# A change to a kernel

A Trainium2 kernel in raw Bass. Each change is traced through the code before it is run; then its result is given, and at the end why.

## The inputs

From the reference program:

~~~python
D_MODEL = 1024
BATCH = 1
SEQ = 1024
DEPTH = 2
DEC_BATCH = 8
DEC_SEQ = 4
PAST_LEN = 4096
PAGE_SIZE = 128
N_EVEN = (DEPTH + 1) // 2
N_ODD = DEPTH // 2
D_A = D_MODEL // 2
CONV_A = 3
D_B = D_MODEL // 2
B_HEADS = 8
B_HEAD_DIM = D_B // B_HEADS
CONV_B = 4
LRU_C = 8.0
D_C = D_MODEL // 2
CONV_C = 31
MLA_HEADS = 8
QK_NOPE = 64
QK_ROPE = 32
V_DIM = D_MODEL // (2 * MLA_HEADS)
Q_RANK = 3 * D_MODEL // 8
KV_RANK = D_MODEL // 4
ROPE_THETA = 10000.0
ATTN_SCALE = (QK_NOPE + QK_ROPE) ** -0.5
Q_BLOCK = 128
N_EXPERTS = 16
N_GROUPS = 4
EXPERTS_PER_GROUP = N_EXPERTS // N_GROUPS
TOP_K = 2
D_EXPERT = D_MODEL // 2
MOE_BLOCK = 128
ALPHA = (2 * DEPTH) ** 0.25
BETA = (8 * DEPTH) ** -0.25
EVEN_IN = 3 * D_A + 2 * D_B
ODD_IN = 2 * D_C + Q_RANK + KV_RANK + QK_ROPE
MIX_OUT_EVEN = D_A + D_B
MIX_OUT_ODD = D_C + MLA_HEADS * V_DIM
kernel_name = 'hybrid_conv_rglru_conformer_mla_moe_step'
~~~

The reference program's inputs, by name, type and shape:

~~~text
x_prompt: float32 [1, 1024, 1024]
x_sample: float32 [8, 4, 1024]
state_conv_a: float32 [1, 8, 2, 512]
state_conv_b: float32 [1, 8, 3, 512]
state_rglru_h: float32 [1, 8, 512]
state_conv_c: float32 [1, 8, 30, 512]
cache_ckv: float32 [320, 1, 128, 256]
cache_kpe: float32 [320, 1, 128, 32]
page_table: int32 [8, 32]
w_in_even: float32 [1, 1024, 2560]
conv_a_w: float32 [1, 3, 512]
conv_b_w: float32 [1, 4, 512]
conv_b_b: float32 [1, 512]
lru_wa: float32 [1, 8, 64, 64]
lru_ba: float32 [1, 512]
lru_wx: float32 [1, 8, 64, 64]
lru_bx: float32 [1, 512]
lru_lambda: float32 [1, 512]
w_out_even: float32 [1, 1024, 1024]
w_in_odd: float32 [1, 1024, 1696]
conv_c_w: float32 [1, 31, 512]
conv_c_b: float32 [1, 512]
ln_c_g: float32 [1, 512]
ln_c_b: float32 [1, 512]
q_norm_g: float32 [1, 384]
w_q_b: float32 [1, 384, 768]
kv_norm_g: float32 [1, 256]
w_uk: float32 [1, 256, 8, 64]
w_uv: float32 [1, 256, 8, 64]
w_out_odd: float32 [1, 1024, 1024]
ln_mix_g: float32 [2, 1024]
ln_mix_b: float32 [2, 1024]
ln_ffn_g: float32 [2, 1024]
ln_ffn_b: float32 [2, 1024]
w_router: float32 [1024, 16]
b_router: float32 [16]
w_exp_in: float32 [2, 16, 1024, 1024]
w_exp_out: float32 [2, 16, 512, 1024]
~~~

## The kernel

This version passes the check below. Parts that the changes do not touch are left out, as marked.

~~~python
# ... lines 1 to 4 stand in the diff
from concourse.alu_op_type import AluOpType as ALU
F32 = mybir.dt.float32
I32 = mybir.dt.int32
U32 = mybir.dt.uint32
ACT = mybir.ActivationFunctionType
AX = mybir.AxisListType
P = 128
D = 1024
KD = D // P
PROMPT, SEQS, STEP = 1024, 8, 4
SAMPLE = SEQS * STEP
TOK = PROMPT + SAMPLE
NT = 9
TOKP = NT * P
ORDER = [0, 1, 2, 3, 4, 5, 8, 6, 7]
SMALL = ORDER.index(8)
# ... lines 21 to 23 left out
ALPHA = 4.0 ** 0.25
EXPERTS, GROUPS, PER_GROUP = 16, 4, 4
F_EXP = 512
# ... lines 27 to 33 stand in the diff
QS = HEADS * STEP
Q_RANK, KV_RANK = 384, 256
SCALE = float(QK) ** -0.5
PAGE, PAST = 128, 4096
# ... lines 38 to 41 left out
CONV_C = 31
# ... lines 43 to 49 stand in the diff
    def __call__(self, ins):
# ... lines 51 to 62 left out
def build(nc, io):
    ctx = contextlib.ExitStack()
    with ctx:
        sems = {}
        def sem(name):
            if name not in sems:
                sems[name] = ctx.enter_context(nc.semaphore(name))
            return sems[name]
        def keep(name, shape, dt=F32):
            return ctx.enter_context(nc.sbuf_tensor(name, shape, dt))
        def phase(stack):
            return lambda name, shape, dt=F32: stack.enter_context(nc.sbuf_tensor(name, shape, dt))
        PS = ctx.enter_context(nc.psum_tensor("PS", [P, 8, 512], F32))
        xT = keep("xT", [P, KD, TOKP])
        yT = keep("yT", [P, KD, TOKP])
        cst = keep("cst", [P, C_N])
        ident, ones, tri = cst[:, C_ID:C_ID + P], cst[:, C_ONE:C_ONE + P], cst[:, C_TRI:C_TRI + P]
# ... lines 80 to 82 left out
        gate = keep("gate", [P, NT, 2])
        dest = keep("dest", [P, NT, 2], I32)
        plan = keep("plan", [P, 3 * EXPERTS + 3], I32)
        stat = keep("stat", [P, 2, 6])
# ... lines 87 to 93 stand in the diff
        with contextlib.ExitStack() as st:
# ... lines 95 to 107 left out
        sb = phase(odd)
# ... lines 109 to 172 left out
        with contextlib.ExitStack() as st:
# ... lines 174 to 176 left out
            xres, xn = xrn[:, 0:3, :], xrn[:, 3:6, :]
# ... lines 178 to 183 left out
            sroot = sb("sroot", [P, 1])
# ... lines 185 to 187 left out
            rk = [sb(f"rk{n}", [P, NT, 1]) for n in range(5)]
# ... lines 189 to 217 stand in the diff
        def smp(x):
            return x[:, PROMPT:TOK].rearrange("p (b t) -> p b t", t=STEP)
        def mul_add(out, x, scalar, acc):
            return nc.vector.scalar_tensor_tensor(out, x, scalar, acc, ALU.mult, ALU.add)
        TT = nc.vector.tensor_tensor
        TS = nc.vector.tensor_scalar
# ... lines 224 to 247 left out
            sp.dma_start(cst[:], io["cst"]).then_inc(sem("in_const"), 16)
# ... lines 249 to 252 left out
        def pe_even(pe):
# ... lines 254 to 257 left out
            with pe.Fori(0, 4) as g:
                for p in range(5):
# ... lines 260 to 263 left out
                            pe.wait_ge(sem("lru_out"), g * 6 + q + 1)
# ... lines 265 to 268 left out
                    for c in range(NC):
# ... lines 270 to 272 left out
                        pe.wait_ge(sem("z_out"), g * 15 + n + 1)
# ... lines 274 to 277 left out
                                                   start=(k == 0), stop=(k == KD - 1))
# ... lines 279 to 286 stand in the diff
            def take(g, p, c, dst, fn, src=None):
                ins = AC(dst, PS[:, (3 * p + c) % 5, 0:CW] if src is None else src, fn)
                ins.then_inc(sem("z_out"), 1)
# ... lines 290 to 298 left out
                act.wait_ge(sem("z_out"), g * 15 + 5 + 3)
# ... lines 300 to 313 left out
                       bias=evp[:, g, k:k + 1]).then_inc(sem("lru_out"), 1)
                act.wait_ge(sem("lru_out"), g * 6 + 3 + 6)
# ... lines 316 to 324 left out
        def dve_even(dve, D):
            nc.vector.memset(lruw[:, :, :], 0.0).then_inc(sem("even_prep"), 1)
            D(nc.vector.memset(lng, 0.0))
            dve.sem_inc(sem("even_prep"), 1)
# ... lines 329 to 335 stand in the diff
            TT(s8[:, 0, :], s8[:, 2, :], lam, ALU.max).then_inc(sem("even_prep"), 1)
# ... lines 337 to 359 left out
                dve.wait_ge(sem("z_out"), g * 15 + 5 + 9)
# ... lines 361 to 374 left out
                dve.wait_ge(sem("z_out"), g * 15 + 5 + 12)
# ... lines 376 to 383 left out
        def pool_even(pool, G):
# ... lines 385 to 393 stand in the diff
                G(CP(evo[:, g, 2:18].rearrange("p (b t) -> p b t", t=2), cas[:, :, STEP:STEP + 2]))
                G(CP(evo[:, g, 18:21], cbp[:, PROMPT:PROMPT + 3]))
                G(CP(evo[:, g, 21:45].rearrange("p (b t) -> p b t", t=3), cbs[:, :, STEP:STEP + 3]))
# ... lines 397 to 402 stand in the diff
            return bass.ds(ORDER[t] * P, P)
        def load_wo(sp, l):
            wout = io["w_out_even" if l == 0 else "w_out_odd"].rearrange("(k p) n -> p k n", p=P)
            for n in range(2):
                sp.dma_start(wo[:, :, n * 512:(n + 1) * 512], wout[:, :, n * 512:(n + 1) * 512]).then_inc(sem("in_wo"), 16)
        def load_ln(sp, name, l):
            sp.dma_start(lng, io[name + "_g"][l, :].partition_broadcast(P)).then_inc(sem("n_in_w"), 16)
# ... lines 410 to 437 stand in the diff
            for k in range(KD):
                ins = nc.tensor.transpose(PS[:, 4 + k // 4, k % 4 * P:k % 4 * P + P], src[:, k * P:(k + 1) * P], ident)
            ins.then_inc(sem("n_tp"), 1)
# ... lines 441 to 447 left out
        def pe_mix(pe, l):
            def turn(t):
                pe.wait_ge(sem("n_ln"), 18 * l + t + 1)
                pe.wait_ge(sem("n_tpo"), 1 + 18 * l + t)
                pe_transpose(xn[:, t % 3, :])
            def route_partial(t):
                pe.wait_ge(sem("n_tpo"), 1 + 18 * l + t + 1)
# ... lines 455 to 460 left out
                pe.wait_ge(sem("m_lg"), 1 + 9 * l + t)
# ... lines 462 to 491 left out
                pe.wait_ge(sem("z_out"), 5 + 60)
# ... lines 493 to 533 left out
            route(NT - 2)
# ... lines 535 to 543 stand in the diff
                    root(act, 18 * l + t)
                if t == SMALL - 1:
                    act.wait_ge(sem("m_part"), l + 1)
                    bank = mix_bank(SMALL)
                    nc.scalar.activation(held.rearrange("p (a b) -> p a b", a=2), PS[:, bank:bank + 2, :], ACT.Copy).then_inc(sem("m_held"), 1)
                if t == NT - 1:
                    act.wait_ge(sem("m_lg"), 1 + 9 * l + t)
                    nc.scalar.activation(rt[0][:, EARLY:t, :], logits[:, EARLY:t, :], ACT.Sigmoid).then_inc(sem("r_sig"), 1)
                act.wait_ge(sem("n_tp"), 18 * l + t + 1)
                part(act)
                nc.scalar.activation(xts[:, :, :].rearrange("p (a b) c -> p a (b c)", a=2), PS[:, 4:6, :], ACT.Copy).then_inc(sem("n_tpo"), 1)
# ... lines 555 to 558 left out
                nc.scalar.activation(lgp, PS[:, 6, 0:P], ACT.Copy).then_inc(sem("m_lp"), 1)
                act.wait_ge(sem("m_rm"), 9 * l + t + 1)
                part(act)
                nc.scalar.activation(logits[:, t, :], PS[:, 7, 0:EXPERTS], ACT.Copy).then_inc(sem("m_lg"), 1)
# ... lines 563 to 569 stand in the diff
            part(dve)
            nc.vector.bn_aggr(mv[:, :], stat[:, :, :].rearrange("p a b -> p (a b)")).then_inc(sem("n_var"), 1)
        def dve_mix(dve, D, l):
            if l == 0:
                dve.sem_inc(sem("m_ps"), 2)
            dve.wait_ge(sem("in_const"), 48)
            dve.wait_ge(sem("n_in_w"), 64 * l + 32)
            for t in range(NT):
# ... lines 578 to 584 stand in the diff
                nc.vector.scalar_tensor_tensor(halves(sx[:, :]), halves(xres[:, s, :]), ALPHA, PS[:, bank:bank + 2, :], ALU.mult, ALU.add
                                               ).then_inc(sem("m_ps"), 1)
# ... lines 587 to 593 stand in the diff
                D(nc.vector.scalar_tensor_tensor(xn[:, s, :], sx[:, :], mv[:, 0:1], lng, ALU.subtract, ALU.mult))
                dve.wait_ge(sem("n_sd"), 18 * l + t + 1)
                D(nc.vector.reciprocal(rstd[:, :], sd[:, :]))
                nc.vector.scalar_tensor_tensor(xn[:, s, :], xn[:, s, :], rstd[:, :], lnb, ALU.mult, ALU.add).then_inc(sem("n_ln"), 1)
        def wide(x, n):
            return x.unsqueeze(len(x.shape)).broadcast_to(list(x.shape) + [n])
        def dve_route(dve, D, l, part_of):
            sc, sel, m, eq, oh1, oh2, A, pos, tmp = rt
# ... lines 602 to 644 left out
            D(nc.vector.tensor_tensor_scan(upto, mask, chosen, 0.0, ALU.mult, ALU.add))
# ... lines 646 to 658 stand in the diff
            D(nc.vector.tensor_copy(dest[:, :, :].rearrange("p t k -> p (t k)"), destf[:, :]))
# ... lines 660 to 667 stand in the diff
            D(TS(plan[:, EXPERTS:2 * EXPERTS], starts[:, :], 1.0 / GR, None, ALU.mult))
# ... lines 669 to 674 left out
            D(mul_add(odd1[:, 2:3], odd1[:, 1:2], -2.0, odd1[:, 0:1]))
# ... lines 676 to 695 stand in the diff
            upto = cum[:, 0:NT, :].rearrange("p t e -> p (t e)").rearrange("p (e t) -> p t e", t=NT)
# ... lines 697 to 699 left out
# ... lines 700 to 710 stand in the diff
            return eng.value_load(plan[0:1, 3 * EXPERTS:3 * EXPERTS + 1], min_val=TOK // GR, max_val=MAX_GR // 2)
        def rounds_of(eng):
            at = 3 * EXPERTS + 1
            return eng.value_load(plan[0:1, at:at + 1], min_val=1, max_val=(MAX_GR // 2 - 2) // 2), eng.value_load(plan[0:1, at + 1:at + 2], min_val=1, max_val=2)
        def total_of(eng):
            return eng.value_load(plan[0:1, 3 * EXPERTS - 1:3 * EXPERTS], min_val=2 * TOK // GR, max_val=MAX_GR)
        def load_w1(sp, e, s):
            w1d = io["w_exp_in"].rearrange("(e k p) n -> p e k n", p=P, k=KD)
            for h in range(2):
                sp.dma_start(w1[s][:, h * 4:h * 4 + 4, :], w1d[:, e, h * 4:h * 4 + 4, :]).then_inc(sem(f"e_in_w1_{s}"), 16)
        def load_w2(sp, e, s):
            w2d = io["w_exp_out"].rearrange("(e k p) n -> p e k n", p=P, k=F_EXP // P)
            sp.dma_start(w2[s], w2d[:, e, :, :]).then_inc(sem(f"e_in_w2_{s}"), 16)
# ... lines 724 to 756 stand in the diff
            def up(s, g):
                pe.wait_ge(sem(u + "xtb"), g + (2 + 1))
# ... lines 759 to 767 left out
                pe.wait_ge(sem(u + "y_out"), g + 1)
# ... lines 769 to 775 left out
            for e in range(EXPERTS):
                s, turn = e % 3, e // 3
                per = 5 if s else 6
# ... lines 779 to 784 stand in the diff
                pe.wait_ge(sem(f"e_in_w2_{s}"), 16 * per * l + turn * 16 + 16)
# ... lines 786 to 793 left out
        def act_experts(act, l):
            u = f"e{l}_"
            act.wait_ge(sem("r_plan"), l + 1)
            pairs = pairs_of(act)
# ... lines 798 to 821 stand in the diff
            dve.sem_inc(sem(u + "ht"), 1)
            dve.wait_ge(sem("r_plan"), l + 1)
            def turn_x(i, n):
                dve.wait_ge(sem(u + f"gx{n}"), i * 16 + 16)
                dve.wait_ge(sem(u + "up"), i * 2 + (n + 1))
                nc.vector.transpose(xtb[:, :, :].rearrange("p k t -> p (k t)"), gx[n]).then_inc(sem(u + "xtb"), 1)
# ... lines 828 to 831 left out
            def turn_h(g, back=0):
                dve.wait_ge(sem(u + "h"), g + (2 - back))
                dve.wait_ge(sem(u + "down"), g + (1 - back))
                nc.vector.transpose(ht[:, :, :].rearrange("p k t -> p (k t)"), hb[:, :]).then_inc(sem(u + "ht"), 1)
# ... lines 836 to 842 stand in the diff
                    gate_up(i * 2 + n + 1)
                    turn_h(i * 2 + n + 1)
                    take_y(i, n, 2 * b + n, earlier)
            turn_x(0, 0)
# ... lines 847 to 852 stand in the diff
# ... lines 853 to 865 left out
        def load_w4(sp, m):
            n, col, width = BLOCKS[m]
# ... lines 868 to 971 stand in the diff
                sp.dma_start(dst, src).then_inc(sem("in_odd"), 16)
            for name, dst in (("wqp", wqp), ("wqs", wqs)):
                sp.dma_start(dst[:], io[name].rearrange("(k p) n -> p k n", p=P)).then_inc(sem("in_attn_w"), 16)
# ... lines 975 to 979 left out
            pe.wait_ge(sem("n_tpo"), 1 + 2 * NT)
# ... lines 981 to 1161 left out
            def turn(u, u0):
                pe.wait_ge(sem("a_w"), u0 + u + 1)
                pe.wait_ge(sem("a_pt"), 1 + u0 + u)
                for b in range(u // 2 + 1):
                    ins = nc.tensor.transpose(PS[:, 4 + b // 4, b % 4 * P:b % 4 * P + P], Pb[u % 2][:, b * P:(b + 1) * P], ident)
                ins.then_inc(sem("a_t"), 1)
            def weigh(t, u0, t0, blocks):
                if blocks[0] == 0:
                    pe.wait_ge(sem("a_pt"), 1 + u0 + 2 * t + 2)
# ... lines 1171 to 1230 left out
                AC(PT[u // 2 % 2 * 2 + u % 2][:, 0:n, :], PS[:, 4:6, :].rearrange("p a (b c) -> p (a b) c", c=P)[:, 0:n, :], ACT.Copy).then_inc(sem("a_pt"), 1)
# ... lines 1232 to 1329 left out
            def gather(b, h):
                pool.indirect_dma_start(out=half_of(b % 2, h), out_offset=None, in_=io["cache"],
                                        in_offset=bass.IndirectOffsetOnAxis(ap=pgi[:, 2 * b + h:2 * b + h + 1].bitcast(U32), axis=0)
                                        ).then_inc(sem(f"in_kv{b % 2}{h}"), 16)
# ... lines 1334 to 1386 left out
                def turn(h, q, k):
                    if q == 0:
                        pe.wait_ge(sem(f"in_kv{s}{h}"), kv_loaded(b, s))
                    free(k)
                    for n in range(8):
                        ins = nc.tensor.transpose(PS[:, k % 2 * 2 + n // 4, n % 4 * P:n % 4 * P + P],
                                                  slot(s, h, 4 * q + n % 4)[:, n // 4 * P:(n // 4 + 1) * P], ident)
                    ins.then_inc(sem("d_t"), 1)
# ... lines 1395 to 1677 left out
            sp.wait_ge(sem("n_tp"), 2 * NT)
# ... lines 1679 to 1698 left out
        def _(pe):
# ... lines 1700 to 1712 left out
# ... lines 1713 to 1726 stand in the diff
# ... lines 1727 to 1754 left out
def constants():
    c = np.zeros((P, C_N), np.float32)
# ... lines 1757 to 1769 stand in the diff
    row = np.arange(QS)[:, None, None, None]
    b, kb, kt = np.arange(SEQS)[None, :, None, None], np.arange(SEQS)[None, None, :, None], np.arange(STEP)[None, None, None, :]
    c[:QS, C_NEW:C_NEW + SEQS * SAMPLE] = np.where((kb == b) & (kt <= row % STEP), 0, -BIG).reshape(QS, -1)
    c[:, C_FOLD:C_FOLD + P] = np.tile(np.eye(QS), (4, 4))
    return c
def rotary():
    half = ROPE // 2
    inv = np.float32(10000.0) ** (-np.arange(half, dtype=np.float32) / np.float32(half))
    pos = np.concatenate([np.arange(PROMPT), np.tile(PAST + np.arange(STEP), SEQS)]).astype(np.float32)
    ang = (pos[None, :] * inv[:, None]).astype(np.float32)
    cos, sin = np.cos(ang).astype(np.float32), np.sin(ang).astype(np.float32)
    return np.tile(np.concatenate([cos, cos]), (4, 1)), np.tile(np.concatenate([-sin, sin]), (4, 1))
def kernel(**inp):
# ... lines 1783 to 1818 left out
    io = {}
    arrays = {name: np.ascontiguousarray(a) for name, a in arrays.items()}
    for name, a in arrays.items():
        io[name] = nc.dram_tensor("in_" + name, list(a.shape), mybir.dt.from_np(a.dtype), kind="ExternalInput").ap()
    arrays = {"in_" + name: a for name, a in arrays.items()}
# ... lines 1824 to 1831 stand in the diff
# ... lines 1832 to 1843 left out
    return tuple(np.ascontiguousarray(a) for a in out)
~~~

## The check

Each version is built for the chip and then run in the instruction-level simulator with its race detector on. The run must end, and the outputs must be finite and agree with the reference within bounds. A version can fail by a data race, a semaphore race, a deadlock, NaN or inf, wrong values, a read of memory that it has not written, or a refusal by the build. The simulator fills memory that was never written with NaN and refuses most reads of bytes that still belong to an earlier tile. The race detector takes semaphore waits and drains, with what follows from them, as order. Queue order serves between TensorE's matmuls and transposes, except in the row-tile case below; on another engine it does not order a compute instruction's write after an earlier compute instruction's read, whatever the distance. It also counts as data races, when nothing orders them, two engines on one PSUM bank and 32-partition quadrant, reads included; two matmuls from different row tiles of one tiling mode into one bank and quadrant; and two Pool instructions in which different Q7 cores both read or both write the same 16 partitions, the cores being counted from each operand's start partition. A wait on an engine's compute instruction covers its earlier compute instructions. Most reads of SBUF or PSUM bytes last written under another tensor's name are refused, padding included.

## Change 1, to the kernel above

~~~diff
--- before.py
+++ after.py
@@ -1,4 +1,5 @@
 import contextlib
+import itertools
 import numpy as np
 import concourse.bass as bass
 from concourse import mybir
@@ -27,7 +28,8 @@
 GR = 32
 QU = P // GR
 MAX_GR = 2 * TOK // GR + 2 * EXPERTS + 2
-NB = MAX_GR + 1
+NB = MAX_GR + 4
+EXP = [p % GROUPS * PER_GROUP + p // GROUPS for p in range(EXPERTS)]
 BIG = 1.0e30
 HEADS, NOPE, ROPE, V_DIM = 8, 64, 32, 64
 QK = NOPE + ROPE
@@ -43,7 +45,8 @@
 EARLY_TAPS, UNIT_TAPS = 7, 6
 OD_W, OD_B, OD_G, OD_LB, OD_S, OD_N = 0, 31, 32, 33, 34, 274
 EV_CA, EV_CB, EV_BB, EV_BA, EV_BX, EV_LAM, EV_SA, EV_SB, EV_H0, EV_N = 0, 3, 7, 8, 9, 10, 11, 27, 51, 59
-C_ID, C_ONE, C_TRI, C_IOTA, C_IOTA4, C_TOK, C_VALID, C_CAUSAL, C_NEW, C_FOLD, C_ROW, C_SUB, C_LANE, C_QUART, C_N = 0, 128, 256, 384, 400, 404, 422, 431, 559, 815, 943, 1071, 1072, 1200, 1201
+C_ID, C_ONE, C_TRI, C_IOTA4, C_TOK, C_VALID, C_OUT, C_CAUSAL, C_NEW, C_FOLD, C_ROW, C_SUB, C_LANE, C_PAD, C_N = itertools.accumulate(
+    (0, P, P, P, 4, 2 * NT, NT, 2 * NT, P, SEQS * SAMPLE, P, NB, 1, GR, NB))
 class Steps:
     def __init__(self, eng, sem, apart=None):
         self.eng, self.sem, self.base, self.n, self.apart = eng, sem, 0, 0, apart
@@ -87,7 +90,7 @@
         mv = keep("mv", [P, 2])
         rstd, nmr = keep("rstd", [P, 1]), keep("nmr", [P, 1])
         sd = keep("sd", [P, 1])
-        epsc = keep("epsc", [P, 1])
+        epsc = keep("epsc", [P, 2])
         lngb = keep("lngb", [P, 2, D])
         lng, lnb = lngb[:, 0, :], lngb[:, 1, :]
         wo = keep("wo", [P, KD, D])
@@ -189,29 +192,30 @@
             cum = sb("cum", [P, NT + 1, EXPERTS])
             cnt = [sb(f"cnt{n}", [P, EXPERTS]) for n in range(4)]
             cnti = sb("cnti", [P, EXPERTS], I32)
-            destf, hif, lof = (sb(n, [P, 2 * NT]) for n in ("destf", "hif", "lof"))
+            destf, hif, lof, away = (sb(n, [P, 2 * NT]) for n in ("destf", "hif", "lof", "away"))
             hii = sb("hii", [P, 2 * NT], I32)
             table = sb("table", [P, NB], I32)
             ohl = wo[:, 0, 0:2 * NT * GR].rearrange("p (q c) -> p q c", c=GR)
-            lanes = wo[:, 1, 0:NB]
+            ohg = wo[:, 2, 0:2 * NT * GR].rearrange("p (q c) -> p q c", c=GR)
+            lanes, glanes = wo[:, 1, 0:NB], wo[:, 1, NB:2 * NB]
             ohh = wo[:, 3:5, :].rearrange("p a b -> p (a b)")[:, 0:2 * NT * NB].rearrange("p (q c) -> p q c", c=NB)
             w2s = sb("w2", [P, 2, F_EXP // P, D])
             held = w2s[:, 1, 0, :]
             w1 = [xT[:, :, 0:2 * F_EXP], yT[:, :, 0:2 * F_EXP], wo]
             w2 = [w2s[:, 0, :, :], w2s[:, 1, :, :], xrn[:, 0:4, :]]
-            y1, y2 = wo[:, 0:3, :], wo[:, 3:6, :]
+            tok = [xres[:, n, :] for n in range(3)] + [wo[:, n, :] for n in range(NT - 3)]
             ex1, ex2 = (yst[:, n, :, :].rearrange("p a b -> p (a b)") for n in (1, 2))
             gx = [ex1[:, 256 * n:256 * (n + 1)] for n in range(2)]
             xtb = ex1[:, 512:768].rearrange("p (k t) -> p k t", t=GR)
             idx2 = sb("idx2", [P, 2], I32)
+            idxy = sb("idxy", [P, 4], I32)
+            gs = sb("gs", [P, NB])
             ex0 = yst[:, 0, :, :].rearrange("p a b -> p (a b)")
-            dg = ex0[:, 0:6 * P].rearrange("p (s k c) -> p s k c", s=3, k=2)
-            alphas = ex0[:, 6 * P:7 * P]
             sg, hb = ex2[:, 0:P], ex2[:, P:2 * P]
             ht = ex2[:, 2 * P:3 * P].rearrange("p (k t) -> p k t", t=GR)
             ysb = [ex0[:, 0:2 * P], ex0[:, 2 * P:4 * P], ex2[:, 3 * P:5 * P], ex2[:, 5 * P:7 * P]]
         xm = [io["xm0"], io["xm1"]]
-        yb = io["yb"]
+        acc = [io["acc0"], io["acc1"]]
         block = ctx.enter_context(nc.Block())
         def part(eng):
             eng.sem_inc(sem("apart"), 1)
@@ -279,8 +283,6 @@
                         ins.then_inc(sem("z_mm"), 1)
         def act_even(act, A):
             AC = nc.scalar.activation
-            act.sem_inc(sem("z_out"), 5)
-            act.sem_inc(sem("lru_out"), 3)
             act.wait_ge(sem("in_wo"), 16)
             act.wait_ge(sem("even_prep"), 3)
             AC(s8[:, 1, :], s8[:, 0, :], ACT.Exp, scale=-1.0).then_inc(sem("lru_act"), 1)
@@ -329,7 +331,8 @@
             D(nc.vector.memset(cbp[:, 0:3], 0.0))
             D(nc.vector.memset(cap[:, 0:2], 0.0))
             D(nc.vector.memset(yT[:, :, TOK:TOKP], 0.0))
-            D(nc.vector.memset(epsc[:, :], 1e-5))
+            D(nc.vector.memset(epsc[:, 0:1], 1e-5))
+            D(nc.vector.memset(epsc[:, 1:2], 1e-5 / ALPHA ** 2))
             dve.wait_ge(sem("in_wo"), 16)
             lam = evp[:, :, EV_LAM]
             D(TS(s8[:, 2, :], lam, -1.0, None, ALU.mult))
@@ -385,9 +388,11 @@
             CP = nc.gpsimd.tensor_copy
             pool.wait_ge(sem("in_w_4"), 16)
             pool.wait_ge(sem("even_prep"), 2)
-            for r in range(2 * TOK, NB * GR, P):
-                n = min(P, NB * GR - r)
-                pool.dma_start(yb[r:r + n, :], lng[0:n, :]).then_inc(sem("yb_rest"), 16)
+            for l in range(2):
+                for n in range(4):
+                    to = xm[l] if n % 2 else acc[l]
+                    r = TOKP + n // 2 * GR // 2
+                    pool.dma_start(to[r:r + GR // 2, :], lng[0:GR // 2, :]).then_inc(sem(f"e{l}_yb{n}"), 16)
             with pool.Fori(0, 4) as g, G.rounds(g, 5, 4):
                 pool.wait_ge(sem("yb_done"), g + 1)
                 G(CP(evo[:, g, 0:2], cap[:, PROMPT:PROMPT + 2]))
@@ -397,6 +402,9 @@
                 G(CP(evo[:, g, 45:46], hh[:, PROMPT - 1:PROMPT]))
                 CP(evo[:, g, 46:54], smp(hh)[:, :, STEP - 1]).then_inc(sem("states_kept"), 1)
             pool.wait_ge(sem("states_kept"), 1 + 4)
+            for l in range(2):
+                for n in range(4):
+                    pool.wait_ge(sem(f"e{l}_yb{n}"), 16)
             pool.dma_start(io["even_states"], evo[:, :, :]).then_inc(sem("out_states"), 16)
             pool.wait_ge(sem("out_states"), 16)
         def rows(t):
@@ -410,28 +418,27 @@
             sp.dma_start(lnb, io[name + "_b"][l, :].partition_broadcast(P)).then_inc(sem("n_in_w"), 16)
         def sp_mix(sp, l):
             x = io["xtok"] if l == 0 else io["x1"]
-            if l == 0:
-                sp.wait_ge(sem("yb_rest"), 16 * (-(-(NB * GR - 2 * TOK) // P)))
             load_ln(sp, "ln_mix", l)
             for s in range(3):
                 sp.dma_start(xres[:, s, :], x[rows(s), :]).then_inc(sem(f"n_in_x{s}"), 16)
             if l == 0:
                 sp.wait_ge(sem("z_mm"), 1 + 12 + 60)
-            load_w1(sp, l * EXPERTS, 0)
-            load_w2(sp, l * EXPERTS, 0)
+            load_w1(sp, l * EXPERTS + EXP[0], 0)
+            load_w2(sp, l * EXPERTS + EXP[0], 0)
             def store(t, s):
                 sp.wait_ge(sem("n_ln"), 18 * l + t + 1)
-                sp.dma_start(xm[l][rows(t), :], xn[:, s, :]).then_inc(sem(f"n_out{s}"), 16)
+                for to in (xm[l], acc[l]):
+                    sp.dma_start(to[rows(t), :], xn[:, s, :]).then_inc(sem(f"n_out{s}"), 16)
             for t in range(NT):
                 store(t, t % 3)
                 if t + 3 < NT:
                     sp.dma_start(xres[:, t % 3, :], x[rows(t + 3), :]).then_inc(sem(f"n_in_x{t % 3}"), 16)
                 if t == 7:
                     sp.wait_ge(sem("m_mm"), 9 * l + NT)
-                    load_w1(sp, l * EXPERTS + 1, 1)
-                    load_w2(sp, l * EXPERTS + 1, 1)
+                    load_w1(sp, l * EXPERTS + EXP[1], 1)
+                    load_w2(sp, l * EXPERTS + EXP[1], 1)
             for s in range(3):
-                sp.wait_ge(sem(f"n_out{s}"), 16 + 96 * l + 48)
+                sp.wait_ge(sem(f"n_out{s}"), 16 + 144 * l + 96)
             sp.sem_inc(sem("m_kept"), 1)
             load_ln(sp, "ln_ffn", l)
         def pe_transpose(src):
@@ -535,9 +542,9 @@
             turn(NT - 1)
             route_partial(NT - 1)
             route(NT - 1)
-        def root(act, n):
+        def root(act, n, of=0):
             act.wait_ge(sem("n_var"), n + 1)
-            nc.scalar.activation(sd[:, :], mv[:, 1:2], ACT.Sqrt, bias=epsc[:, :]).then_inc(sem("n_sd"), 1)
+            nc.scalar.activation(sd[:, :], mv[:, 1:2], ACT.Sqrt, bias=epsc[:, of:of + 1]).then_inc(sem("n_sd"), 1)
         def act_mix(act, l):
             for t in range(NT):
                 if t != SMALL + 1:
@@ -563,7 +570,7 @@
                 if t == EARLY - 1:
                     act.wait_ge(sem("m_lg"), 1 + 9 * l + t + 1)
                     nc.scalar.activation(rt[0][:, 0:EARLY, :], logits[:, 0:EARLY, :], ACT.Sigmoid).then_inc(sem("r_sig"), 1)
-                    nc.scalar.activation(sroot[:, :], epsc[:, :], ACT.Sqrt)
+                    nc.scalar.activation(sroot[:, :], epsc[:, 0:1], ACT.Sqrt)
         def moments(dve, D, x):
             for h in range(2):
                 D(nc.vector.bn_stats(stat[:, h, :], x[:, h * 512:(h + 1) * 512]))
@@ -578,7 +585,7 @@
                 s, bank = t % 3, mix_bank(t)
                 if t == NT - 1:
                     dve_route(dve, D, l, 0)
-                dve.wait_ge(sem(f"n_in_x{s}"), 16 + 96 * l + t // 3 * 16 + 16)
+                dve.wait_ge(sem(f"n_in_x{s}"), 16 + 80 * l + t // 3 * 16 + 16)
                 dve.wait_ge(sem("m_mm"), 9 * l + t + 1)
                 part(dve)
                 halves = lambda x: x.rearrange("p (a b) -> p a b", a=2)
@@ -587,7 +594,7 @@
                 dve.wait_ge(sem("m_ps"), 9 * l + t + 2 + 1)
                 moments(dve, D, sx)
                 dve.wait_ge(sem("n_var"), 18 * l + t + 1)
-                dve.wait_ge(sem(f"n_out{s}"), 16 + 96 * l + t // 3 * 16)
+                dve.wait_ge(sem(f"n_out{s}"), 16 + 144 * l + t // 3 * 32)
                 if t >= 3:
                     dve.wait_ge(sem("n_tp"), 18 * l + t - 3 + 1)
                 part(dve)
@@ -646,13 +653,15 @@
             TT(before, upto, chosen, ALU.subtract).then_inc(sem("r_chosen"), 1)
             dve.wait_ge(sem("r_count"), l + 1)
             room, ends, starts = cnt[1], cnt[2], cnt[3]
-            D(TS(cnti[:, :], PS[:, 1, 0:EXPERTS], GR - 1.0, None, ALU.add))
+            D(TS(cnti[:, :].rearrange("p (e g) -> p e g", g=GROUPS), PS[:, 1, 0:EXPERTS].rearrange("p (g e) -> p e g", g=GROUPS), GR - 1.0, None, ALU.add))
             D(TS(cnti[:, :], cnti[:, :], 5, None, ALU.logical_shift_right))
             D(nc.vector.tensor_copy(cnt[0][:, :], cnti[:, :]))
             D(TS(room[:, :], cnt[0][:, :], 2.0, float(GR), ALU.max, ALU.mult))
             D(nc.vector.tensor_tensor_scan(ends[:, :], cst[:, C_ONE:C_ONE + EXPERTS], room[:, :], 0.0, ALU.mult, ALU.add))
             D(TT(starts[:, :], ends[:, :], room[:, :], ALU.subtract))
-            D(TT(pos[:, :, :], PS[:, 0, 0:NT * EXPERTS].rearrange("p (e t) -> p t e", t=NT), starts[:, :].unsqueeze(1).broadcast_to([P, NT, EXPERTS]), ALU.add))
+            by_place = starts[:, :].rearrange("p (e g) -> p g e", g=GROUPS)
+            D(TT(pos[:, :, :].rearrange("p t (g e) -> p t g e", g=GROUPS), PS[:, 0, 0:NT * EXPERTS].rearrange("p (g e t) -> p t g e", g=GROUPS, t=NT),
+                 by_place.unsqueeze(1).broadcast_to([P, NT, GROUPS, PER_GROUP]), ALU.add))
             for k, oh in enumerate((oh1, oh2)):
                 D(TT(tmp[:, :, :], pos[:, :, :], oh[:, :, :], ALU.mult))
                 D(TR(destf[:, :].rearrange("p (t k) -> p t k", k=2)[:, :, k:k + 1], tmp[:, :, :], AX.X, ALU.add))
@@ -660,8 +669,11 @@
             D(TS(hii[:, :], dest[:, :, :].rearrange("p t k -> p (t k)"), 5, None, ALU.logical_shift_right))
             D(nc.vector.tensor_copy(hif[:, :], hii[:, :]))
             D(mul_add(lof[:, :], hif[:, :], -float(GR), destf[:, :]))
-            D(TT(ohl, cst[:, C_LANE:C_LANE + GR].unsqueeze(1).broadcast_to([P, 2 * NT, GR]), wide(lof[:, :], GR), ALU.is_equal))
-            D(TT(ohl, ohl, wide(cst[:, C_TOK:C_TOK + 2 * NT], GR), ALU.mult))
+            D(TS(hii[:, :], dest[:, :, :].rearrange("p t k -> p (t k)"), QU * GR - 1, None, ALU.bitwise_and))
+            D(TT(away[:, :], cst[:, C_TOK:C_TOK + 2 * NT], hii[:, :], ALU.subtract))
+            D(TT(lof[:, :], lof[:, :], cst[:, C_OUT:C_OUT + 2 * NT], ALU.add))
+            D(TT(ohg, cst[:, C_LANE:C_LANE + GR].unsqueeze(1).broadcast_to([P, 2 * NT, GR]), wide(lof[:, :], GR), ALU.is_equal))
+            D(TT(ohl, ohg, wide(away[:, :], GR), ALU.mult))
             for q in range(0, 2 * NT, 6):
                 TT(ohh[:, q:q + 6, :], cst[:, C_ROW:C_ROW + NB].unsqueeze(1).broadcast_to([P, 6, NB]), wide(hif[:, q:q + 6], NB),
                    ALU.is_equal).then_inc(sem("r_place"), 1)
@@ -676,20 +688,23 @@
             D(TS(plan[:, 3 * EXPERTS - 1:3 * EXPERTS], odd1[:, 0:1], 2.0, None, ALU.mult))
             D(TS(plan[:, 3 * EXPERTS + 2:3 * EXPERTS + 3], odd1[:, 2:3], -1.0, None, ALU.add))
             D(nc.vector.tensor_copy(plan[:, 3 * EXPERTS:3 * EXPERTS + 2], odd1i[:, 0:2]))
-            dve.wait_ge(sem("r_table"), 2 * l + 2)
-            TS(table[:, :], PS[:, 3, 0:NB], float(QU), cst[:, C_QUART:C_QUART + 1], ALU.mult, ALU.add).then_inc(sem("r_plan"), 1)
+            dve.wait_ge(sem("r_table"), 4 * l + 2)
+            mul_add(table[:, :], PS[:, 3, 0:NB], float(QU), cst[:, C_PAD:C_PAD + NB]).then_inc(sem("r_plan"), 1)
             for k, oh in enumerate((oh1, oh2)):
                 D(TT(eq[:, :, :], sc[:, :, :], oh[:, :, :], ALU.mult))
                 D(TR(rk[2 + k][:, :, :], eq[:, :, :], AX.X, ALU.add))
             D(TT(rk[4][:, :, :], rk[2][:, :, :], rk[3][:, :, :], ALU.add))
             D(nc.vector.reciprocal(rk[4][:, :, :], rk[4][:, :, :]))
             for k in range(2):
-                D(TT(gate[:, :, k:k + 1], rk[2 + k][:, :, :], rk[4][:, :, :], ALU.mult))
+                D(nc.vector.scalar_tensor_tensor(gate[:, :, k:k + 1], rk[2 + k][:, :, :], 1.0 / ALPHA, rk[4][:, :, :], ALU.mult, ALU.mult))
+            TT(ohg, ohg, wide(gate[:, :, :].rearrange("p t k -> p (t k)"), GR), ALU.mult).then_inc(sem("r_place"), 1)
         def act_route(act, A, l):
             act.wait_ge(sem("m_lg"), 1 + 9 * l + NT)
             nc.scalar.activation(rt[0][:, NT - 1:NT, :], logits[:, NT - 1:NT, :], ACT.Sigmoid).then_inc(sem("r_sig"), 1)
-            act.wait_ge(sem("r_table"), 2 * l + 1)
+            act.wait_ge(sem("r_table"), 4 * l + 1)
             nc.scalar.activation(lanes, PS[:, 2, 0:NB], ACT.Copy).then_inc(sem("r_lanes"), 1)
+            act.wait_ge(sem("r_table"), 4 * l + 3)
+            nc.scalar.activation(glanes, PS[:, 4, 0:NB], ACT.Copy).then_inc(sem("r_lanes"), 1)
         def pe_route(pe, l):
             pe.wait_ge(sem("r_chosen"), l + 1)
             a, before = (rt[n][:, :, :].rearrange("p t e -> p (t e)") for n in (8, 3))
@@ -700,11 +715,17 @@
             for q in range(2 * NT):
                 j = q % 4
                 if q % 6 == 0:
-                    pe.wait_ge(sem("r_place"), 3 * l + q // 6 + 1)
+                    pe.wait_ge(sem("r_place"), 4 * l + q // 6 + 1)
                 ins = nc.tensor.matmul(PS[j * GR:(j + 1) * GR, 2, 0:NB], ohl[:, q, :], ohh[:, q, :], start=(q < 4), stop=(q >= 2 * NT - 4))
             ins.then_inc(sem("r_table"), 1)
-            pe.wait_ge(sem("r_lanes"), l + 1)
+            pe.wait_ge(sem("r_lanes"), 2 * l + 1)
             nc.tensor.matmul(PS[:, 3, 0:NB], cst[:, C_FOLD:C_FOLD + P], lanes, start=True, stop=True).then_inc(sem("r_table"), 1)
+            pe.wait_ge(sem("r_place"), 4 * l + 4)
+            pe.wait_ge(sem("n_tpo"), 1 + 18 * l + NT)
+            for q in range(2 * NT):
+                j = q % 4
+                ins = nc.tensor.matmul(PS[j * GR:(j + 1) * GR, 4, 0:NB], ohg[:, q, :], ohh[:, q, :], start=(q < 4), stop=(q >= 2 * NT - 4))
+            ins.then_inc(sem("r_table"), 1)
         def first_of(eng, e):
             return eng.value_load(plan[0:1, e + EXPERTS:e + EXPERTS + 1] if isinstance(e, int) else plan[0:1, bass.ds(e + EXPERTS, 1)], min_val=0, max_val=MAX_GR - 2)
         def pairs_of(eng):
@@ -724,33 +745,61 @@
         def sp_experts(sp, l):
             sp.wait_ge(sem("r_plan"), l + 1)
             sp.wait_ge(sem(f"e{l}_xtb"), 2 + 2)
-            load_w1(sp, l * EXPERTS + 2, 2)
-            load_w2(sp, l * EXPERTS + 2, 2)
+            sp.wait_ge(sem("r_gates"), l + 1)
+            load_w1(sp, l * EXPERTS + EXP[2], 2)
+            load_w2(sp, l * EXPERTS + EXP[2], 2)
             for e in range(3, EXPERTS):
                 first = first_of(sp, e - 2)
                 sp.wait_ge(sem(f"e{l}_up"), first + 1)
-                load_w1(sp, l * EXPERTS + e, e % 3)
+                load_w1(sp, l * EXPERTS + EXP[e], e % 3)
                 sp.wait_ge(sem(f"e{l}_down"), first + 1)
-                load_w2(sp, l * EXPERTS + e, e % 3)
-            sp.wait_ge(sem(f"e{l}_down"), first_of(sp, EXPERTS - 1) + 1)
-            for s in range(3):
-                sp.dma_start(xres[:, s, :], xm[l][rows(s), :]).then_inc(sem(f"n_in_x{s}"), 16)
+                load_w2(sp, l * EXPERTS + EXP[e], e % 3)
         def pool_experts(pool, l):
             u = f"e{l}_"
             pool.wait_ge(sem("m_kept"), l + 1)
             pool.wait_ge(sem("r_plan"), l + 1)
-            x = xm[l].rearrange("t (q c) -> (t q) c", q=QU)
+            x, y = (a.rearrange("t (q c) -> (t q) c", q=QU) for a in (xm[l], acc[l]))
+            def fetch(i, n):
+                nc.gpsimd.tensor_copy(idx2[:, n:n + 1], table[:, bass.ds(i * 2 + n, 1)]).then_inc(sem(u + "idx"), 1)
+            def gather(n):
+                pool.indirect_dma_start(out=gx[n], out_offset=None, in_=x,
+                                        in_offset=bass.IndirectOffsetOnAxis(ap=idx2[:, n:n + 1].bitcast(U32), axis=0)
+                                        ).then_inc(sem(u + f"gx{n}"), 16)
+            def ask(i, n):
+                pool.wait_ge(sem(u + "xtb"), i * 2 + n + 1)
+                fetch(i, n)
+                pool.wait_ge(sem(u + "idx"), i * 2 + n + 1)
+                part(pool)
+                gather(n)
+            def granule(i, n, slot):
+                g = i * 2 + n
+                pool.wait_ge(sem(u + "xtb"), g + 5)
+                fetch(i + 2, n)
+                pool.wait_ge(sem(u + "idx"), g * 2 + (4 + 1))
+                part(pool)
+                gather(n)
+                give(i, n, slot)
+            def give(i, n, slot, back=0):
+                g = i * 2 + (n - 2 * back)
+                pool.wait_ge(sem(u + "y_out"), i * 2 + (n + 2 - 2 * back))
+                nc.gpsimd.tensor_copy(idxy[:, slot:slot + 1], table[:, bass.ds(g, 1)]).then_inc(sem(u + "idx"), 1)
+                pool.wait_ge(sem(u + "idx"), i * 4 + (n + 1 if back else 2 * n + 6))
+                part(pool)
+                pool.indirect_dma_start(out=y, out_offset=bass.IndirectOffsetOnAxis(ap=idxy[:, slot:slot + 1].bitcast(U32), axis=0),
+                                        in_=ysb[slot], in_offset=None, compute_op=ALU.add).then_inc(sem(u + f"yb{slot}"), 16)
             pairs = pairs_of(pool)
-            with pool.Fori(0, pairs) as i:
+            quads, rest = rounds_of(pool)
+            for g in range(4):
+                ask(g // 2, g % 2)
+            with pool.Fori(0, quads) as j:
+                for b in range(2):
+                    for n in range(2):
+                        granule(j * 2 + b, n, 2 * b + n)
+            with pool.Fori(0, rest) as r:
                 for n in range(2):
-                    g = i * 2 + n
-                    pool.wait_ge(sem(u + "xtb"), g + 1)
-                    nc.gpsimd.tensor_copy(idx2[:, n:n + 1], table[:, bass.ds(g, 1)]).then_inc(sem(u + "idx"), 1)
-                    pool.wait_ge(sem(u + "idx"), g + 1)
-                    part(pool)
-                    pool.indirect_dma_start(out=gx[n], out_offset=None, in_=x,
-                                            in_offset=bass.IndirectOffsetOnAxis(ap=idx2[:, n:n + 1].bitcast(U32), axis=0)
-                                            ).then_inc(sem(u + f"gx{n}"), 16)
+                    granule(quads * 2 + r, n, n)
+            for n in range(2):
+                give(pairs, n, 2 + n, 1)
         def pe_experts(pe, l):
             u = f"e{l}_"
             pe.wait_ge(sem("r_plan"), l + 1)
@@ -779,6 +828,9 @@
                 pe.wait_ge(sem(f"e_in_w1_{s}"), 32 * per * l + turn * 32 + 32)
                 part(pe)
                 up(s, g0)
+                if e == 0:
+                    pe.wait_ge(sem("r_lanes"), 2 * l + 2)
+                    nc.tensor.matmul(PS[:, 5, 0:NB], cst[:, C_FOLD:C_FOLD + P], glanes, start=True, stop=True).then_inc(sem("r_table"), 1)
                 if e > 0:
                     following = first_of(pe, e + 1) if e + 1 < EXPERTS else total_of(pe)
                     down((s + 2) % 3, g0 - 1)
@@ -798,24 +850,13 @@
             def silu(g, back=0):
                 act.wait_ge(sem(u + "up"), g + (2 - back))
                 nc.scalar.activation(sg[:, :], PS[:, 0, 0:P], ACT.Silu).then_inc(sem(u + "sg"), 1)
-            def store(i, n, slot, back=0):
-                act.wait_ge(sem(u + "y_out"), i * 2 + (n + 2 - 2 * back))
-                act.dma_start(yb[bass.ds((i - back) * (2 * GR) + n * GR, GR), :].rearrange("t (q c) -> q t c", q=QU), ysb[slot]
-                              ).then_inc(sem(u + f"yb{slot}"), 16)
-            def pair(i, b):
+            silu(0)
+            act.wait_ge(sem("r_table"), 4 * l + 4)
+            nc.scalar.activation(gs[:, :], PS[:, 5, 0:NB], ACT.Copy).then_inc(sem("r_gates"), 1)
+            with act.Fori(0, pairs - 1) as i:
                 for n in range(2):
                     silu(i * 2 + n + 1)
-                    store(i, n, 2 * b + n)
-            silu(0)
-            quads, rest = rounds_of(act)
-            with act.Fori(0, quads) as j:
-                for b in range(2):
-                    pair(j * 2 + b, b)
-            with act.Fori(0, rest) as r:
-                pair(quads * 2 + r, 0)
             silu(pairs * 2, 1)
-            for n in range(2):
-                store(pairs, n, 2 + n, 1)
         def dve_experts(dve, l):
             u = f"e{l}_"
             dve.sem_inc(sem(u + "h"), 1)
@@ -836,7 +877,7 @@
             def take_y(i, n, slot, earlier, back=0):
                 dve.wait_ge(sem(u + "down"), i * 2 + (n + 2 - 2 * back))
                 dve.wait_ge(sem(u + f"yb{slot}"), earlier * 16 + 16)
-                nc.vector.tensor_copy(ysb[slot], PS[:, 1, 0:2 * P]).then_inc(sem(u + "y_out"), 1)
+                TS(ysb[slot], PS[:, 1, 0:2 * P], gs[:, bass.ds(i * 2 + (n - 2 * back), 1)], None, ALU.mult).then_inc(sem(u + "y_out"), 1)
             def pair(i, b, earlier):
                 for n in range(2):
                     turn_x(i + 1, n)
@@ -847,6 +888,7 @@
             turn_x(0, 1)
             gate_up(0)
             turn_h(0)
+            dve.wait_ge(sem("r_gates"), l + 1)
             pairs = pairs_of(dve)
             quads, rest = rounds_of(dve)
             with dve.Fori(0, quads) as j:
@@ -868,104 +910,81 @@
             w_in = io["w_in_odd"].rearrange("(k p) n -> p k n", p=P)
             src = w_in[:, :, col:col + width] if col is not None else io["w_kpe"].rearrange("(k p) n -> p k n", p=P)
             sp.dma_start(W4[:, m % 4, :, 0:width], src).then_inc(sem(f"in_w_{m % 4}"), 16)
+        def row_sem(t):
+            return f"j_in{t - 3}" if 3 <= t < 6 else f"n_in_x{t % 3}"
+        def row_count(t, l):
+            return 16 * l + 16 if 3 <= t < 6 else 16 + 80 * l + 48 + t // 6 * 16 + 16
         def sp_ffn(sp, l):
             out = io["x1"] if l == 0 else io["y"]
+            pairs = pairs_of(sp)
+            quads, rest = rounds_of(sp)
+            sp.wait_ge(sem(f"e{l}_gx0"), pairs * 16 + 16)
+            sp.wait_ge(sem(f"e{l}_gx1"), pairs * 16 + 16)
+            for n in range(2):
+                sp.wait_ge(sem(f"e{l}_yb{n}"), (quads + rest) * 16 + 16)
+                sp.wait_ge(sem(f"e{l}_yb{2 + n}"), quads * 16 + 32)
             for t in range(NT):
-                if t + 3 < NT:
-                    sp.wait_ge(sem("f_sum"), 9 * l + t + 1)
-                    sp.dma_start(xres[:, t % 3, :], xm[l][rows(t + 3), :]).then_inc(sem(f"n_in_x{t % 3}"), 16)
-                if l == 0 and 1 <= t < 5:
-                    load_w4(sp, t - 1)
+                if t >= 6:
+                    sp.wait_ge(sem(row_sem(t)), row_count(t - 6, l))
+                sp.dma_start(tok[t], acc[l][rows(t), :]).then_inc(sem(row_sem(t)), 16)
+            if l == 0:
+                for m in range(4):
+                    load_w4(sp, m)
+            for t in range(NT):
                 sp.wait_ge(sem("n_ln"), 18 * l + 9 + t + 1)
-                sp.dma_start(out[rows(t), :], xn[:, t % 3, :]).then_inc(sem(f"n_out{t % 3}"), 16)
+                sp.dma_start(out[rows(t), :], tok[t]).then_inc(sem(f"n_out{t % 3}"), 16)
             for s in range(3):
-                sp.wait_ge(sem(f"n_out{s}"), 16 + 96 * l + 96)
+                sp.wait_ge(sem(f"n_out{s}"), 16 + 144 * l + 144)
         def pool_ffn(pool, l):
-            pairs = pairs_of(pool)
-            quads, rest = rounds_of(pool)
-            for n in range(2):
-                pool.wait_ge(sem(f"e{l}_yb{n}"), (quads + rest) * 16 + 16)
-                pool.wait_ge(sem(f"e{l}_yb{2 + n}"), quads * 16 + 32)
-            part(pool)
+            pool.wait_ge(sem("n_in_w"), 64 * l + 64)
             for t in range(NT):
-                if t >= 3:
-                    pool.wait_ge(sem("f_sum"), 9 * l + t - 3 + 1)
-                for k, dst in enumerate((y1, y2)):
-                    pool.indirect_dma_start(out=dst[:, t % 3, :], out_offset=None, in_=yb,
-                                            in_offset=bass.IndirectOffsetOnAxis(ap=dest[:, t, k:k + 1].bitcast(U32), axis=0)
-                                            ).then_inc(sem(f"f_g{t % 3}"), 16)
+                pool.wait_ge(sem("j_hat"), 9 * l + t + 1)
+                nc.gpsimd.tensor_tensor(tok[t], tok[t], lng, ALU.mult).then_inc(sem("j_mul"), 1)
         def pe_ffn(pe, l):
-            def add_up(t):
-                s = t % 3
-                pe.wait_ge(sem(f"n_in_x{s}"), 16 + 96 * l + 48 + t // 3 * 16 + 16)
-                pe.wait_ge(sem("f_diag"), 9 * l + t + 1)
-                if t >= 2:
-                    pe.wait_ge(sem("f_free"), 9 * l + t - 2 + 1)
-                part(pe)
-                for n in range(2):
-                    nc.tensor.matmul(PS[:, 2 - t % 2 * 2 + n, :], alphas, xres[:, s, n * 512:(n + 1) * 512], start=True, stop=False)
-                pe.wait_ge(sem(f"f_g{s}"), 96 * l + t // 3 * 32 + 32)
-                for n in range(2):
-                    for k, y in enumerate((y1, y2)):
-                        ins = nc.tensor.matmul(PS[:, 2 - t % 2 * 2 + n, :], dg[:, s, k, :], y[:, s, n * 512:(n + 1) * 512], start=False, stop=(k == 1))
-                ins.then_inc(sem("f_sum"), 1)
-            def turn(t):
-                if l == 0:
+            if l == 0:
+                for t in range(NT):
                     pe.wait_ge(sem("n_ln"), 9 + t + 1)
                     pe.wait_ge(sem("n_tpo"), 1 + 9 + t)
-                    pe_transpose(xn[:, t % 3, :])
-            for t in range(NT):
-                add_up(t)
-                if t > 0:
-                    turn(t - 1)
-            turn(NT - 1)
+                    pe_transpose(tok[t])
         def act_ffn(act, A, l):
             AC = nc.scalar.activation
-            def diagonals(t):
-                if t >= 3:
-                    act.wait_ge(sem("f_sum"), 9 * l + t - 3 + 1)
-                A(AC(dg[:, t % 3, 0, :], ident, ACT.Copy, scale=gate[:, t, 0:1]))
-                AC(dg[:, t % 3, 1, :], ident, ACT.Copy, scale=gate[:, t, 1:2]).then_inc(sem("f_diag"), 1)
             def channel_major(t):
-                if l == 0:
-                    act.wait_ge(sem("n_tp"), 9 + t + 1)
-                    part(act)
-                    AC(xT[:, :, rows(t)], PS[:, 4:6, :].rearrange("p a (b c) -> p (a b) c", c=P), ACT.Copy).then_inc(sem("n_tpo"), 1)
-            quads, rest = rounds_of(act)
-            for n in range(2):
-                act.wait_ge(sem(f"e{l}_yb{n}"), (quads + rest) * 16 + 16)
-            part(act)
-            A(AC(alphas, ident, ACT.Copy, scale=ALPHA))
-            for t in range(3):
-                diagonals(t)
+                act.wait_ge(sem("n_tp"), 9 + t + 1)
+                part(act)
+                AC(xT[:, :, rows(t)], PS[:, 4:6, :].rearrange("p a (b c) -> p (a b) c", c=P), ACT.Copy).then_inc(sem("n_tpo"), 1)
             for t in range(NT):
-                root(act, 18 * l + 9 + t)
-                if t + 3 < NT:
-                    diagonals(t + 3)
-                if t > 0:
-                    channel_major(t - 1)
-            channel_major(NT - 1)
+                root(act, 18 * l + 9 + t, 1)
+                act.wait_ge(sem("j_nmr"), 9 * l + t + 1)
+                part(act)
+                AC(tok[t], tok[t], ACT.Identity, scale=rstd[:, :], bias=nmr[:, :]).then_inc(sem("j_hat"), 1)
+                if l == 0 and t >= 3:
+                    channel_major(t - 3)
+            if l == 0:
+                for t in range(NT - 3, NT):
+                    channel_major(t)
         def dve_ffn(dve, D, l):
             n0 = 18 * l + 9
+            def add(t):
+                dve.wait_ge(sem("j_mul"), 9 * l + t + 1)
+                part(dve)
+                TT(tok[t], tok[t], lnb, ALU.add).then_inc(sem("n_ln"), 1)
             dve.wait_ge(sem("n_in_w"), 64 * l + 64)
             for t in range(NT):
-                s, bank = t % 3, 2 - t % 2 * 2
-                dve.wait_ge(sem("f_sum"), 9 * l + t + 1)
-                for h in range(2):
-                    D(nc.vector.bn_stats(stat[:, h, :], PS[:, bank + h, :]))
-                nc.vector.bn_aggr(mv[:, :], stat[:, :, :].rearrange("p a b -> p (a b)")).then_inc(sem("n_var"), 1)
-                dve.wait_ge(sem("n_var"), n0 + t + 1)
-                dve.wait_ge(sem(f"n_out{s}"), 16 + 96 * l + 48 + t // 3 * 16)
-                if l == 0 and t >= 3:
-                    dve.wait_ge(sem("n_tp"), 9 + t - 3 + 1)
+                dve.wait_ge(sem(row_sem(t)), row_count(t, l))
                 part(dve)
-                halves = lambda x: x.rearrange("p (a b) -> p a b", a=2)
-                nc.vector.scalar_tensor_tensor(halves(xn[:, s, :]), PS[:, bank:bank + 2, :], mv[:, 0:1], halves(lng), ALU.subtract, ALU.mult
-                                               ).then_inc(sem("f_free"), 1)
+                moments(dve, D, tok[t])
+                if t >= 2:
+                    add(t - 2)
                 dve.wait_ge(sem("n_sd"), n0 + t + 1)
+                if t >= 1:
+                    dve.wait_ge(sem("j_hat"), 9 * l + t)
+                part(dve)
                 D(nc.vector.reciprocal(rstd[:, :], sd[:, :]))
-                dve.wait_ge(sem("f_free"), 9 * l + t + 1)
-                nc.vector.scalar_tensor_tensor(xn[:, s, :], xn[:, s, :], rstd[:, :], lnb, ALU.mult, ALU.add).then_inc(sem("n_ln"), 1)
+                nc.vector.scalar_tensor_tensor(nmr[:, :], mv[:, 0:1], -1.0, rstd[:, :], ALU.mult, ALU.mult).then_inc(sem("j_nmr"), 1)
+                if t + 1 < NT:
+                    dve.wait_ge(sem("j_nmr"), 9 * l + t + 1)
+            for t in range(NT - 2, NT):
+                add(t)
         def sp_odd(sp):
             for dst, src in ((odp[:], io["od_pack"]), (gqk[:, 0:5], io["gqk"]), (cosq[:], io["cosq"]), (sinq[:], io["sinq"]),
                              (wuv[:], io["wuv"].rearrange("(k p) n -> p k n", p=P)), (pages[:], io["page_table"])):
@@ -1713,14 +1732,13 @@
             pe_ffn(pe, 1)
         @block.scalar
         def _(act):
+            act.sem_inc(sem("z_out"), 5)
+            act.sem_inc(sem("lru_out"), 3)
+            for name in ("n_tpo", "m_lg", "a_pt"):
+                act.sem_inc(sem(name), 1)
             load_input(act)
             act.dma_start(evp[:], io["ev_pack"]).then_inc(sem("in_wo"), 16)
             A = Steps(act, sem("act_step"))
-            for name in ("n_tpo", "m_lg", "a_pt"):
-                act.sem_inc(sem(name), 1)
-            for l in range(2):
-                for n in range(4):
-                    act.sem_inc(sem(f"e{l}_yb{n}"), 16)
             act_even(act, A)
             act_mix(act, 0)
             act_route(act, A, 0)
@@ -1757,13 +1775,13 @@
     c[:, C_ID:C_ID + P] = np.eye(P)
     c[:, C_ONE:C_ONE + P] = 1
     c[:, C_TRI:C_TRI + P] = np.triu(np.ones((P, P)), 1)
-    c[:, C_IOTA:C_IOTA + 16] = np.arange(16, 0, -1)
     c[:, C_IOTA4:C_IOTA4 + 4] = np.arange(4, 0, -1)
     tok = np.arange(P)[:, None] + P * np.array(ORDER)[None, :]
-    c[:, C_TOK:C_TOK + 2 * NT] = np.repeat(np.where(tok < TOK, tok, 0), 2, axis=1)
-    c[:, C_ROW:C_ROW + P] = np.arange(P)
-    c[:, C_LANE:C_LANE + P] = np.arange(P) % GR
-    c[:, C_QUART] = np.arange(P) // GR
+    c[:, C_TOK:C_TOK + 2 * NT] = np.repeat(np.where(tok < TOK, tok, 0), 2, axis=1) - TOK
+    c[:, C_ROW:C_ROW + NB] = np.arange(NB)
+    c[:, C_LANE:C_LANE + GR] = np.arange(GR)
+    c[:, C_PAD:C_PAD + NB] = QU * (TOK + np.arange(P)[:, None] % GR + GR * (np.arange(NB)[None, :] % QU)) + np.arange(P)[:, None] // GR
+    c[:, C_OUT:C_OUT + 2 * NT] = np.repeat(np.where(tok < TOK, 0, 2 * GR), 2, axis=1)
     c[:, C_SUB] = np.arange(P) % SUBS
     c[:, C_VALID:C_VALID + NT] = tok < TOK
     c[:, C_CAUSAL:C_CAUSAL + P] = np.where(np.arange(P)[None, :] <= np.arange(P)[:, None], 0, -BIG)
@@ -1824,8 +1842,8 @@
     for name, shape in (("y", [TOKP, D]), ("even_states", [P, 4, 54]), ("odd_states", [P, 4, 270]),
                         ("out_ckvT", [KV_RANK, TOK]), ("out_kpeT", [ROPE, TOK])):
         io[name] = nc.dram_tensor(name, shape, F32, kind="ExternalOutput").ap()
-    for name, shape, dt in (("xm0", [TOKP, D], F32), ("xm1", [TOKP, D], F32), ("x1", [TOKP, D], F32),
-                            ("yb", [NB * GR, D], F32)):
+    for name, shape, dt in (("xm0", [TOKP + GR, D], F32), ("xm1", [TOKP + GR, D], F32), ("x1", [TOKP, D], F32),
+                            ("acc0", [TOKP + GR, D], F32), ("acc1", [TOKP + GR, D], F32)):
         io[name] = nc.dram_tensor(name, shape, dt, kind="Internal").ap()
     build(nc, io)
     nc.compile()
~~~

### Trace

1. Hunks in order.
- `NB` goes 101 to 104 (`MAX_GR` = 66+32+2 = 100) and `EXP` is new. The `cst` columns come from `accumulate`. `epsc` gets two columns.
- New names: `away`, `ohg`, `glanes`, `tok`, `idxy`, `gs`, `acc`. `y1`, `y2`, `dg`, `alphas` go.
- Initial increments move to the head of the scalar block. The `e{l}_yb{n}` credits become Pool DMAs of zeros, and SP's `yb_rest` wait goes.
- Mix stores each tile twice, so the `n_out` constants change; the `n_in_x` constants change too.
- Route uses place order, signed offsets and a gate table through PSUM banks 4 and 5.
- Experts: Pool gathers two pairs ahead and scatter-adds into `acc`. ACT does silu and copies `gs`. DVE scales by `gs`.
- FFN is one in-place layer norm over `tok`, with `j_*` semaphores.

2. Constants. There are 15 names and 15 widths: IOTA4 384, TOK 388, VALID 406, OUT 415, CAUSAL 433, NEW 561, FOLD 817, ROW 945, SUB 1049, LANE 1050, PAD 1082, N 1186. Every writer's width fits its gap. `ohh` needs 18*104 = 1872 of 2048 elements, and `glanes` ends at 208 of 1024. These hold.

3. Is the table arithmetic right? A real entry gives 4*(tok-1056-(dest&127)) + 4*(1056+lane+32*(g%4)) + quarter. `dest&127` equals lane+32*(g%4), so the result is 4*tok+quarter. An empty lane keeps 4*(1056..1183)+quarter, inside `TOKP + GR` = 1184 rows. Invalid tokens have `lof` raised by 64, so neither `ohl` nor `ohg` matches. Gates on padding are 0.

4. Place order. `EXP[p]` = p%4*4+p//4, and counts are read "(g e) -> e g" into "(e g)", which is the same map. `pos` adds `starts` as g, e with steps 1 and 4 under t. That is three free dimensions, within the 3-D patterns the Trainium skill gives for tensor_tensor in the VectorE operand page. The weight loads use `EXP[e]` and `first_of` is by place, so they agree.

5. Who writes padding rows 1152..1183? Four DMAs per layer: n=0,1 at row 1152, n=2,3 at 1168, 16 rows each, alternately to `acc` and `xm`. Rows 1056..1151 come from the store of tile 8. Pool waits for every `e{l}_yb{n}` before `even_states`, so the gathers read written rows. Each semaphore then stands at 16, the old credit.

6. Those DMAs read `lng[0:16]`, and `load_ln(sp, "ln_mix", 0)` overwrites `lng`. The old guard on SP was `yb_rest`, now gone. Pool now waits before it issues the `out_states` DMA, so an SP wait on `out_states` ahead of `sp_mix` would cover it. SP's code before `sp_mix(0)` is left out. `xres` is loaded at the same point without a printed wait, so some order with the even phase, whose space this phase probably reuses, is likely there. The later `z_mm` wait leaves some doubt. This stays open.

7. Route semaphores. `r_place` is 3+1 = 4 per layer, and PE waits 4l+1..4l+4. `r_table` is 1 for `ohl`, 2 for fold, 3 for `ohg`, 4 for the gate fold. DVE waits 4l+2, ACT 4l+1, 4l+3 and 4l+4. `r_lanes` is two per layer. Bank 4 was last read by ACT's `xts` copy, and PE waits `n_tpo` 1+18l+9 for it, which also frees bank 5. The in-place `ohg` multiply follows a D on both gates. PE writes four quadrants with `start=(q < 4)`, one start per quadrant, which the PSUM page's zero region allows.

8. Does the gate fold deadlock? PE does `up` for granule 0, then waits for `r_lanes` 2l+2, which `act_route` gives before `act_experts`. ACT does `silu(0)` and waits for `r_table` 4l+4. DVE waits for `r_gates` only after `turn_h(0)`. No cycle. SP loads `wo` as slot 2 only after `r_gates`, when `glanes` and `ohg` are finished with.

9. ACT lost its `y_out` waits. Can `silu(g+1)` overwrite `sg` before DVE reads it? It waits for `up` g+3. PE's `up` rewrites bank 0, which DVE must have left; the exact line in 759 to 767 is left out. Silu counts: granule 0, then 1..2*pairs-2, then wait 2*pairs+1 for the last. The trips match.

10. Pool counts. Asks give idx 1..4. Granule g waits `xtb` g+5, that is 2 credits plus `turn_x` through g+2, fetches g+4 and waits 2g+5; give waits 2g+6 (i*4+2n+6). After pairs-1 rounds idx is 4*pairs, and the tail waits 4*pairs+n+1. `gx` gets pairs+1 increments, and SP waits pairs*16+16. The highest column is 2*50+1 = 101, under 104. `idx2` and `idxy` are rewritten only after their DMA's consumer was seen.

11. Can two scatter-adds in flight hit one row? If a token's two experts share a group (the selection is partly left out), their places differ by at least 4, with three experts of at least two granules between: distance at least 7. In flight are at most about five back. Padding rows repeat every 4 granules. In quads, g-4 had the same slot and is waited for. With `rest` = 2, the second rest pair uses slot n again, and no wait names slot 2+n from g-4; its order hangs on the later DMAs of Pool's queue that were waited for. A clash there would also need padding at the same lane in granules 2*pairs-4 or -3 and four before. That asks a very small last expert, so it depends on data and is improbable.

12. The accumulate goes out from Pool, as the DMA page demands. Indices within one granule are distinct: one expert, distinct padding lanes. `acc` is stored before `m_kept`, which Pool waits for. Both hold.

13. FFN counts. `n_out`: 3*32+3*16 = 144. `n_in_x`: 48+32 = 80, and row_count gives +64 then +80. `yb`: quads+rest+1 and quads+2 increments, matching SP. `tok` overlays slot 2 of `w1` and `w2`, and all downs precede the `yb` waits.

14. FFN order, t=0, 4, 8. `mv` is rewritten after `n_sd` and `j_nmr`; `sd` after ACT's `j_nmr` wait; `rstd` and `nmr` after `j_hat` 9l+t. ACT's in-place write follows `n_var`, Pool's follows `j_hat`, and DVE's add follows `j_mul`. ACT's `channel_major(t-3)` needs add(t-3), issued in DVE trip t-1, so no cycle. Algebra: x + y*gate/ALPHA with eps/ALPHA² equals the old norm.

15. Weighing. Counts, values and slots agree. The riskiest new access is the scatter-add into `acc`, closed by `dve.wait_ge(sem(u + f"yb{slot}"), earlier * 16 + 16)` together with the place order. The remaining doubt is a data race on `lng` at `load_ln`, hanging on left-out SP lines, and then the rare padding clash. The forecast is a pass, with a race as the main alternative.

Verdict before the run: it passes the check (chance of passing: 66 in 100).

### Result

The version passed the check. It also gave the right result on a Trainium2 chip.

## Why change 1 passed

A near version failed with a data race:

~~~text
RaceCondition: Single-core race (core 0)
WRITE(idxy) without proper synchronization with prior op READ(idxy) that updates e0_yb0 to 304, but this WRITE only waited on e0_yb0 >= 288.
Prior Instruction I-1276 :  PL DMACopy out=[dt.float32@acc0_set:[[256, 4608], [1, 256]]] in=[dt.float32@yst_set:[[3072, 128], [1, 256]], dt.uint32@idxy_set:[[4, 128], [1, 1]], R[Pool_last_index_1274]] queue=qPoolDynamic mode=Copy oob_is_err=True cce_op=AluOpType.add single_packet=False ant_dge_precooked=False  update:S[e0_yb0]+=16
Current Instruction I-1247 :  PL TensorCopy out=[dt.int32@idxy_set:[[4, 128], [1, 1]]] in=[dt.int32@table_set:R[Pool_tmp_1250][[104, 128], [1, 1]]]  update:S[e0_idx]++1
~~~

From that version to this one (the hunks that bear on the fault; 7 others are left out):

~~~diff
--- before.py
+++ after.py
@@ -770,12 +775,14 @@
                 g = i * 2 + n
                 pool.wait_ge(sem(u + "xtb"), g + 5)
-                nc.gpsimd.tensor_copy(idxy[:, slot:slot + 1], table[:, bass.ds(g, 1)]).then_inc(sem(u + "idx"), 1)
                 fetch(i + 2, n)
-                pool.wait_ge(sem(u + "idx"), g * 2 + (4 + 2))
+                pool.wait_ge(sem(u + "idx"), g * 2 + (4 + 1))
                 part(pool)
                 gather(n)
                 give(i, n, slot)
             def give(i, n, slot, back=0):
+                g = i * 2 + (n - 2 * back)
                 pool.wait_ge(sem(u + "y_out"), i * 2 + (n + 2 - 2 * back))
+                nc.gpsimd.tensor_copy(idxy[:, slot:slot + 1], table[:, bass.ds(g, 1)]).then_inc(sem(u + "idx"), 1)
+                pool.wait_ge(sem(u + "idx"), i * 4 + (n + 1 if back else 2 * n + 6))
                 part(pool)
                 pool.indirect_dma_start(out=y, out_offset=bass.IndirectOffsetOnAxis(ap=idxy[:, slot:slot + 1].bitcast(U32), axis=0),
@@ -793,6 +800,4 @@
                     granule(quads * 2 + r, n, n)
             for n in range(2):
-                nc.gpsimd.tensor_copy(idxy[:, 2 + n:3 + n], table[:, bass.ds(pairs * 2 + n - 2, 1)]).then_inc(sem(u + "idx"), 1)
-                pool.wait_ge(sem(u + "idx"), pairs * 4 + (n + 1))
                 give(pairs, n, 2 + n, 1)
         def pe_experts(pe, l):
~~~

The easiest place to break is reuse of an `idxy` column while the earlier scatter-add still reads its offsets. Issue order on Pool does not order that DMA's read before a later Pool write, so a completion wait must.

In this version `give` first runs `pool.wait_ge(sem(u + "y_out"), i * 2 + (n + 2 - 2 * back))` and only then copies into `idxy`. The y_out value comes from `take_y` of the same granule, which had run `dve.wait_ge(sem(u + f"yb{slot}"), earlier * 16 + 16)`. The slot's previous scatter has therefore landed. The y_out starting credit is not printed; g + 2 meaning granule g implies 1.

The near version copied `idxy` in `granule` right after the `xtb` wait for g + 5. That covers `turn_x` of granule g + 2, which DVE issues before `take_y` of granule g, so the slot's own `yb` wait was not included. The message shows this: I-1247 had covered `e0_yb0` only to 288, while I-1276, reading `idxy`, brings it to 304, one DMA more. The tail copy likewise stood before its `give`, and it moved too.

The rule comes from the stated check and the message. The DMA page agrees that the completion semaphore is the order to rely on.

The trace in hindsight. Step 15 decided it: it names the scatter-add as the riskiest access and quotes the `yb{slot}` wait. Step 10 covers the `idxy` rewrite in one clause, correct but without the y_out line that closes it. The counts recompute: 15 constants ending at 1186, 144 and 80 per layer, idx 2g+5 and 2g+6, highest column 101.

Steps 6 and 9 rested on left-out lines, and step 11 partly did. The pass shows no race reported on `lng` or `sg` in the simulator. The padding clash of step 11 with `rest` = 2 does not stand: `take_y` waits on `yb{n}` for the scatter of g-2, which Pool issued after that of g-4 on the same queue, and by the DMA page each engine's increment lands only after its earlier writes. It would have touched only padding rows, with zero addends.

To carry over. When an offset column for an indirect DMA is rewritten per slot, check that the wait before the rewrite covers that slot's own previous DMA, not just an earlier event of the engine that does the slot wait.
